# A change to a kernel

A Trainium2 kernel in Tile. Each change is traced through the code before it is run; then its result is given, and at the end why.

## The inputs

From the reference program:

~~~python
D_MODEL = 1024
BATCH = 1
SEQ = 256
DEPTH = 2
HEAD_DIM = 64
GDN_WIDTH = 3 * D_MODEL // 8
CONV_WIDTH = D_MODEL // 4
FOX_WIDTH = D_MODEL - GDN_WIDTH - CONV_WIDTH
MIX_WIDTH = GDN_WIDTH + CONV_WIDTH + FOX_WIDTH
GDN_HEADS = GDN_WIDTH // HEAD_DIM
FOX_HEADS = FOX_WIDTH // HEAD_DIM
GDN_SHORT_CONV = 4
GDN_CHUNK = 64
CONV_KERNEL = 31
FOX_BLOCK = 128
FFN_DENSE = ((8 * D_MODEL // 3 + 127) // 128) * 128
N_EXPERTS = 8
TOP_K = 2
FFN_EXPERT = 7 * D_MODEL // 2
MOE_BLOCK = 128
N_DENSE = (DEPTH + 1) // 2
N_MOE = DEPTH // 2
DEEPNORM_ALPHA = (2 * DEPTH) ** 0.25
DEEPNORM_BETA = (8 * DEPTH) ** -0.25
LN_EPS = 1e-5
NORM_EPS = 1e-6
IN_SIZES = (GDN_WIDTH, GDN_WIDTH, GDN_WIDTH, GDN_HEADS, GDN_HEADS, GDN_WIDTH,
            2 * CONV_WIDTH,
            FOX_WIDTH, FOX_WIDTH, FOX_WIDTH, FOX_HEADS)
IN_COLS = sum(IN_SIZES)
kernel_name = 'hybrid_gdn_conformer_fox_moe_deepnorm'
~~~

The reference program's inputs, by name, type and shape:

~~~text
x: float32 [1, 256, 1024]
w_in: float32 [2, 1024, 3218]
mix_scale: float32 [2, 1024]
w_out: float32 [2, 1024, 1024]
gdn_conv_w: float32 [2, 4, 1152]
gdn_a_log: float32 [2, 6]
gdn_dt_bias: float32 [2, 6]
gdn_norm_w: float32 [2, 64]
cnv_dw_w: float32 [2, 31, 256]
cnv_dw_b: float32 [2, 256]
cnv_ln_g: float32 [2, 256]
cnv_ln_b: float32 [2, 256]
fox_f_bias: float32 [2, 6]
ln_mix_g: float32 [2, 1024]
ln_mix_b: float32 [2, 1024]
ln_ffn_g: float32 [2, 1024]
ln_ffn_b: float32 [2, 1024]
ffn_w1: float32 [1, 1024, 2816]
ffn_w3: float32 [1, 1024, 2816]
ffn_w2: float32 [1, 2816, 1024]
moe_router: float32 [1, 1024, 8]
moe_w1: float32 [1, 8, 1024, 3584]
moe_w3: float32 [1, 8, 1024, 3584]
moe_w2: float32 [1, 8, 3584, 1024]
~~~

## The kernel

This version passes the check below. Parts that the changes do not touch are left out, as marked.

~~~python
from contextlib import ExitStack, nullcontext
import concourse.bass as bass
import concourse.tile as tile
from concourse import mybir
from concourse._compat import with_exitstack
F32 = mybir.dt.float32
F32R = mybir.dt.float32r
I32 = mybir.dt.int32
AF = mybir.ActivationFunctionType
OP = mybir.AluOpType
AX = mybir.AxisListType
PSUM = bass.MemoryType.PSUM
D = 1024
SEQ = 256
NB = 2
HD = 64
H = 6
# ... lines 18 to 23 stand in the diff
ORDER = 'TQVGFKkRCab'
TURNS = [None] + [0] * 21
FFN_DENSE = 2816
FFN_EXPERT = 3584
NE = 8
ALPHA = 4.0 ** 0.25
LN_EPS = 1e-5
NORM_EPS = 1e-6
BIG = 1.0e30
C_Q, C_K, C_V, C_DEC, C_GATE, C_GLU = 0, 384, 768, 1152, 1164, 1548
C_FQ, C_FK, C_FV = 2060, 2444, 2828
R_C4, R_C31, R_CB, R_LG, R_LB, R_MS, R_NW, R_ROWS = 0, 36, 98, 100, 102, 104, 112, 113
@with_exitstack
def tile_hybrid_decoder(ctx: ExitStack, tc: tile.TileContext, x_in, w_in, mix_scale, w_out, gdn_conv_w,
                        gdn_a_log, gdn_dt_bias, gdn_norm_w, cnv_dw_w, cnv_dw_b, cnv_ln_g, cnv_ln_b,
                        fox_f_bias, ln_mix_g, ln_mix_b, ln_ffn_g, ln_ffn_b, ffn_w1, ffn_w3, ffn_w2,
                        moe_router, moe_w1, moe_w3, moe_w2, out, stop=None):
    nc = tc.nc
    V, S, G, T = nc.vector, nc.scalar, nc.gpsimd, nc.tensor
    cst = ctx.enter_context(tc.tile_pool(name="cst", bufs=1))
    wp = {"more": None, "n": 0,
          "base": ctx.enter_context(tc.tile_pool(name="wgt", bufs=1, side="right", reuse_waits="tile"))}
    WB = (3, 2, 2)
    def more_weights(name):
        stack = ctx.enter_context(ExitStack())
        wp["more"] = stack.enter_context(tc.tile_pool(name=name, bufs=1, side="right", reuse_waits="tile"))
        wp["stack"] = stack
    def fewer_weights():
        wp["stack"].close()
        wp["more"] = None
    iot = cst.tile([128, 128], F32, name="iot")
    G.iota(iot, pattern=[[1, 128]], base=0, channel_multiplier=-1, allow_small_or_imprecise_dtypes=True)
    ident = cst.tile([128, 128], F32, name="ident")
    V.tensor_scalar(ident, iot, 0.0, None, op0=OP.is_equal)
    upper = cst.tile([128, 128], F32, name="upper")
    V.tensor_scalar(upper, iot, 0.0, None, op0=OP.is_ge)
    supper = cst.tile([128, 128], F32, name="supper")
    V.tensor_scalar(supper, iot, 0.0, None, op0=OP.is_gt)
    ones = cst.tile([128, 128], F32, name="ones")
    V.memset(ones, 1.0)
    bd = cst.tile([128, 128], F32, name="bd")
    V.memset(bd, 0.0)
    V.memset(bd[:64, :64], 1.0)
    V.memset(bd[64:, 64:], 1.0)
    ubd = cst.tile([128, 128], F32, name="ubd")
    V.tensor_mul(ubd, upper, bd)
    tmp_stack = ctx.enter_context(ExitStack())
    tmp = tmp_stack.enter_context(tc.tile_pool(name="tmp", bufs=1, side="right"))
    jp = tmp.tile([128, 64], F32, name="jp")
    up64 = cst.tile([128, 64], F32, name="up64")
    id64 = cst.tile([128, 64], F32, name="id64")
    msk_dt = cst.tile([128, 64], F32, name="msk_dt")
    for p in range(2):
        V.tensor_copy(jp[64 * p:64 * p + 64], iot[64 * p:64 * p + 64, 64 * p:64 * p + 64])
    V.tensor_scalar(up64, jp, 0.0, None, op0=OP.is_ge)
    V.tensor_scalar(id64, jp, 0.0, None, op0=OP.is_equal)
    V.tensor_scalar(msk_dt, up64, 2.0 * BIG, -BIG, op0=OP.mult, op1=OP.add)
    ci = tmp.tile([128, 64], I32, name="ci")
    ri = tmp.tile([128, 64], I32, name="ri")
    G.iota(ci, pattern=[[1, 64]], base=0, channel_multiplier=0)
    G.iota(ri, pattern=[[0, 64]], base=0, channel_multiplier=1)
    V.tensor_scalar(ri, ri, 63, None, op0=OP.bitwise_and)
    V.tensor_tensor(ri, ri, ci, op=OP.bitwise_xor)
    xr = tmp.tile([128, 64], F32, name="xr")
    V.tensor_copy(xr, ri)
    xlo_ = tmp.tile([128, 64], F32, name="xlo_")
    V.tensor_scalar(xlo_, jp, 0.0, None, op0=OP.is_lt)
    V.tensor_mul(xlo_, xlo_, xr)
    lvl = []
    for k in range(6):
        m = cst.tile([128, 64], F32, name=f"lvl{k}")
        V.tensor_scalar(m, xlo_, float(2 ** (k + 1)), None, op0=OP.is_lt)
        V.scalar_tensor_tensor(m, xlo_, float(2 ** k), m, op0=OP.is_ge, op1=OP.mult)
        lvl.append(m)
    lvl0t = cst.tile([128, 64], F32, name="lvl0t")
    V.tensor_scalar(lvl0t, jp, 0.0, None, op0=OP.is_gt)
    V.tensor_mul(lvl0t, lvl0t, xr)
    V.tensor_scalar(lvl0t, lvl0t, 1.0, None, op0=OP.is_equal)
    tmp_stack.close()
    fmask = cst.tile([128, 384], F32, name="fmask")
    V.tensor_scalar(fmask[:, 0:128], iot, 0.0, BIG, op0=OP.is_gt, op1=OP.mult)
    V.memset(fmask[:, 128:256], 0.0)
    V.tensor_copy(fmask[:, 256:384], fmask[:, 0:128])
    mhalf = cst.tile([128, 16], F32, name="mhalf")
    V.memset(mhalf, -0.5)
    xt = cst.tile([128, NB, D], F32, name="xt")
    for b in range(NB):
        nc.sync.dma_start(xt[:, b, :], x_in[0, b * 128:(b + 1) * 128, :])
    par, small = [], []
    for l in range(2):
        pt = cst.tile([128, 128], F32, name=f"par{l}")
        sm = cst.tile([128, 18], F32, name=f"small{l}")
        par.append(pt)
        small.append(sm)
    rt = cst.tile([128, 8, NE], F32, name="rt")
    def load_params(l, q):
        rows = cst.tile([R_ROWS, 128], F32, name="rows", tag="rows", bufs=1)
        q.dma_start(rows[R_C4:R_C31], gdn_conv_w[l].rearrange("k (i c) -> (k i) c", c=128))
        for i, t in enumerate((gdn_a_log, gdn_dt_bias, fox_f_bias)):
            q.dma_start(small[l][:, 6 * i:6 * i + 6],
                        bass.AP(tensor=t.tensor, offset=t.offset + l * H, ap=[[0, 128], [1, H]]))
        q.dma_start(rows[R_C31:R_CB], cnv_dw_w[l].rearrange("k (i c) -> (k i) c", c=128))
        q.dma_start(rows[R_CB:R_LG], cnv_dw_b[l].rearrange("(i c) -> i c", c=128))
        q.dma_start(rows[R_LG:R_LB], cnv_ln_g[l].rearrange("(i c) -> i c", c=128))
        q.dma_start(rows[R_LB:R_MS], cnv_ln_b[l].rearrange("(i c) -> i c", c=128))
        q.dma_start(rows[R_MS:R_NW], mix_scale[l].rearrange("(i c) -> i c", c=128))
        for s in range(2):
            q.dma_start(rows[R_NW:R_ROWS, 64 * s:64 * s + 64], gdn_norm_w[l].rearrange("(o c) -> o c", o=1))
        return rows
    def turn_params(l, rows, p):
        T.transpose(p[:, :R_ROWS], rows, ident[:R_ROWS, :R_ROWS])
        V.tensor_copy(par[l][:, :R_ROWS], p[:, :R_ROWS])
        V.tensor_scalar(par[l][:, R_MS:R_MS + 3], par[l][:, R_MS:R_MS + 3], par[l][:, R_NW:R_NW + 1], None,
                        op0=OP.mult)
        V.tensor_scalar(par[l][:, R_C31:R_CB], par[l][:, R_C31:R_CB], 0.5, None, op0=OP.mult)
        S.activation(small[l][:, 0:6], small[l][:, 0:6], AF.Exp)
        V.tensor_scalar(small[l][:, 0:6], small[l][:, 0:6], -1.0, None, op0=OP.mult)
    def bcast_row(dst, src_row):
        nc.gpsimd.dma_start(dst, bass.AP(tensor=src_row.tensor, offset=src_row.offset, ap=[[0, 128], [1, D]]))
    rows_ = [load_params(0, nc.scalar), None]
# ... lines 144 to 160 stand in the diff
            T.matmul(o, a[0], b[0], start=first and i == 0, stop=False)
            if wide:
                T.matmul(o, a[1], b[0], start=False, stop=False)
            else:
                T.matmul(o, a[0], b[1], start=False, stop=False)
        for i, (a, b) in enumerate(terms):
            if wide:
                T.matmul(o, a[0], b[1], start=False, stop=last and i == n - 1)
            else:
                T.matmul(o, a[1], b[0], start=False, stop=last and i == n - 1)
    def rsqrt_small(dst, src, n, eps, scale, pool):
        V.tensor_scalar(dst, src, scale, eps, op0=OP.mult, op1=OP.add)
        G.tensor_tensor(dst, dst, mhalf[:, :n], op=OP.pow)
    xhl = [cst.tile([128, 8, SEQ], F32R, name=n) for n in ("xth", "xtl")]
    def transpose_x(b, mk):
        for g in range(2):
            p = mk()
            for j in range(4):
                k = 4 * g + j
                T.transpose(p[:, j * 128:(j + 1) * 128], xt[:, b, k * 128:(k + 1) * 128], ident)
            pv = p.rearrange("p (j t) -> p j t", j=4)
            hi = xhl[0][:, 4 * g:4 * g + 4, b * 128:(b + 1) * 128]
            lo = xhl[1][:, 4 * g:4 * g + 4, b * 128:(b + 1) * 128]
            S.activation(hi, pv, AF.Copy)
            V.tensor_sub(lo, pv, hi.bitcast(F32))
    def layer_norm_block(b, y, gam, bet, lp):
        xb = xt[:, b, :]
        r = lp.tile([128, D], F32, name="lnr", tag="lnr", bufs=2) if y else xb
        for h, yy in enumerate(y or ()):
            V.scalar_tensor_tensor(r[:, 512 * h:512 * h + 512], xb[:, 512 * h:512 * h + 512], ALPHA, yy,
                                   op0=OP.mult, op1=OP.add)
        st = lp.tile([128, 2, 6], F32, name="lnst", tag="lnst", bufs=2)
        for h in range(2):
            V.bn_stats(st[:, h, :], r[:, 512 * h:512 * h + 512])
        mv = lp.tile([128, 2], F32, name="lnmv", tag="lnmv", bufs=2)
        V.bn_aggr(mv, st)
        rs = lp.tile([128, 1], F32, name="lnrs", tag="lnrs", bufs=2)
        rsqrt_small(rs, mv[:, 1:2], 1, LN_EPS, 1.0, lp)
        V.scalar_tensor_tensor(r, r, mv[:, 0:1], gam, op0=OP.subtract, op1=OP.mult)
        V.scalar_tensor_tensor(xb, r, rs, bet, op0=OP.mult, op1=OP.add)
    def store_x(src):
        for b in range(NB):
            nc.sync.dma_start(out[0, b * 128:(b + 1) * 128, :], src[:, b, :])
    def mixer(l):
        W = w_in[l].rearrange("(j p) c -> p j c", p=128)
        P = par[l]
        if wp["more"]:
            fewer_weights()
        with ExitStack() as es:
            mp = es.enter_context(tc.tile_pool(name=f"mixed{l}", bufs=1, reuse_waits="tile"))
            ps = es.enter_context(tc.tile_pool(name=f"mps{l}", bufs=1, space=PSUM, reuse_waits="tile"))
            inner = es.enter_context(ExitStack())
            gp = inner.enter_context(tc.tile_pool(name=f"mix{l}", bufs=1, reuse_waits="tile"))
# ... lines 214 to 223 left out
            mix = [mp.tile([128, 8, SEQ], F32R, name=n, tag=n) for n in ("mxh", "mxl")]
            def put_mixed(i, t, src, f):
                hi, lo = mix[0][:, i, t], mix[1][:, i, t]
                S.activation(hi, src, AF.Copy, scale=f)
                V.scalar_tensor_tensor(lo, src, f, hi.bitcast(F32), op0=OP.mult, op1=OP.subtract)
            turns = []
            def in_turn():
                k = turns.pop(0) if turns else None
                return nullcontext() if k is None else tc.issue_after(chain[min(k, len(chain) - 1)])
            def proj_tiles(c0, n, use):
                i = 0
                while i < n:
                    k = min(2, n - i)
                    w = load(W[:, :, c0 + 128 * i:c0 + 128 * (i + k)], 8, 128 * k)
                    for a in range(k):
                        p = pj()
                        with in_turn():
                            mm3(p[:, :SEQ], [((w[0][:, j, a * 128:a * 128 + 128], w[1][:, j, a * 128:a * 128 + 128]),
                                              (xhl[0][:, j, :], xhl[1][:, j, :])) for j in range(8)],
                                True, True, False)
                        use(i + a, p[:, :SEQ])
                    i += k
            def proj_tok(c0, n, use):
                w = load(W[:, :, c0:c0 + n], 8, n)
                for b in range(NB):
                    p = pj()
                    t = slice(b * 128, b * 128 + 128)
                    with in_turn():
                        mm3(p[:, :n], [((xhl[0][:, j, t], xhl[1][:, j, t]), (w[0][:, j, :], w[1][:, j, :]))
# ... lines 253 to 255 left out
            gs = gp.tile([128, NB, GW], F32, name="gs")
            def use_dz(b, p):
                V.tensor_copy(dz[:, b, :], p[:, 0:12])
                S.activation(gs[:, b, 0:244], p[:, 12:256], AF.Silu)
            proj_tok(C_DEC, 256, use_dz)
            sm = small[l]
            def softplus(dst, z, n):
                e = gp.tile([128, NB, 6], F32, name="spe", tag="spe", bufs=2)
                V.scalar_tensor_tensor(e, z, -1.0, z, op0=OP.mult, op1=OP.min)
                S.activation(e, e, AF.Exp)
                S.activation(e, e, AF.Ln, bias=1.0)
                V.scalar_tensor_tensor(dst, z, 0.0, e, op0=OP.max, op1=OP.add)
            gg = gp.tile([128, NB, H], F32, name="gg")
            V.tensor_add(dz[:, :, 0:6], dz[:, :, 0:6], sm[:, None, 6:12].to_broadcast([128, NB, H]))
            softplus(gg, dz[:, :, 0:6], 6)
            V.tensor_mul(gg, gg, sm[:, None, 0:6].to_broadcast([128, NB, H]))
            bet = gp.tile([128, NB, H], F32, name="bet")
            S.activation(bet, dz[:, :, 6:12], AF.Exp, scale=-1.0)
# ... lines 274 to 277 left out
            for b in range(NB):
                T.matmul(pg[:, 12 * b:12 * b + 6], ubd, gg[:, b, :], start=True, stop=True)
                T.matmul(pg[:, 12 * b + 6:12 * b + 12], bd, gg[:, b, :], start=True, stop=True)
            V.tensor_copy(gcs.rearrange("p b k h -> p (b k h)"), pg[:, :24])
            egc = gp.tile([128, NB, H], F32, name="egc")
            S.activation(egc, gcs[:, :, 0, :], AF.Exp)
            egd = gp.tile([128, NB, H], F32, name="egd")
            V.tensor_sub(egd, gcs[:, :, 1, :], gcs[:, :, 0, :])
            S.activation(egd, egd, AF.Exp)
            egl = gp.tile([128, 4, 3], F32, name="egl")
            pg = g1()
            for b in range(NB):
                for p in range(2):
                    for hp in range(2):
                        T.matmul(pg[64 * hp:64 * hp + 64, 3 * (2 * b + p):3 * (2 * b + p) + 3],
                                 bd[:, 64 * p:64 * p + 64], gg[:, b, hp::2], start=True, stop=True)
            S.activation(egl.rearrange("p c i -> p (c i)"), pg[:, :12], AF.Exp)
            DT = []
            for b in range(NB):
                r = gp.tile([128, H, 64], F32, name="drow", tag="sc", bufs=4)
                G.tensor_mul(r, up64[:, None, :].to_broadcast([128, H, 64]),
                             gg[:, b, :, None].to_broadcast([128, H, 64]))
                p = g1()
                T.matmul(p[:, :384], bd, r.rearrange("p h c -> p (h c)"), start=True, stop=True)
                d = gp.tile([128, H, 64], F32, name="dt", tag="dt", bufs=2)
                V.tensor_sub(d, p[:, :384].rearrange("p (h c) -> p h c", h=H),
                             gcs[:, b, 0, :, None].to_broadcast([128, H, 64]))
                V.tensor_tensor(d, d, msk_dt[:, None, :].to_broadcast([128, H, 64]), op=OP.min)
                S.activation(d, d, AF.Exp)
                DT.append(d)
            def short_conv(g, keep):
                def use(i, p):
                    ch = 3 * g + i
                    cv = gp.tile([128, SEQ], F32, name="cv", tag="cv", bufs=6)
                    c = R_C4 + 27 + ch
                    S.activation(cv, p, AF.Copy, scale=P[:, c:c + 1])
# ... lines 314 to 357 left out
            for b in range(NB):
# ... lines 359 to 362 left out
                kn = scaled(kt[b], rk[b], "kn", "sc", 4)
# ... lines 364 to 372 left out
            def in_chunk(b, left, name):
                p = g1(), g1()
                for h in range(H):
                    hp, i = h % 2, h // 2
                    hs = slice(64 * hp, 64 * hp + 64)
# ... lines 378 to 497 left out
            def fox_heads(tiles):
                for i in tiles:
# ... lines 500 to 505 left out
                    for hp in range(2):
                        h = 2 * i + hp
                        hs = slice(64 * hp, 64 * hp + 64)
# ... lines 509 to 526 left out
                        pt = f1()
# ... lines 528 to 541 left out
            def recurrence():
# ... lines 543 to 562 left out
                for b in range(NB):
# ... lines 564 to 566 left out
                    for c in range(2):
# ... lines 568 to 571 left out
                        else:
                            pve, pvo = g1(), g1()
                            for h in range(H):
                                hp, i = h % 2, h // 2
                                hs = slice(64 * hp, 64 * hp + 64)
# ... lines 577 to 582 left out
                            for h in range(H):
                                hp, i = h % 2, h // 2
                                hs = slice(64 * hp, 64 * hp + 64)
# ... lines 586 to 590 left out
                        if n < 3:
# ... lines 592 to 600 left out
                            else:
                                V.tensor_mul(sn, ST, egl[:, n, :, None].to_broadcast([128, 3, 64]))
# ... lines 603 to 611 left out
                    OA.append(o)
            steps = dict(R=recurrence, Q=queries, V=values, G=glu, C=long_conv, F=fox_values, K=lambda: fox_qk(0, 2),
# ... lines 614 to 617 left out
            for b in range(NB):
                sq = gp.tile([128, H, HD], F32, name="osq", tag="sc", bufs=4)
                S.activation(sq, OA[b], AF.Square)
# ... lines 621 to 624 left out
                V.tensor_mul(og, OA[b], gs[:, b, :].rearrange("p (h d) -> p h d", h=H))
# ... lines 626 to 628 left out
                for i in range(3):
                    T.transpose(p[:, 128 * i:128 * i + 128], ov[:, 128 * i:128 * i + 128], ident)
                    put_mixed(i, slice(128 * b, 128 * b + 128), p[:, 128 * i:128 * i + 128],
                              P[:, R_MS + i:R_MS + 1 + i])
            for b in range(NB):
                p = f1()
                for i in range(2):
                    T.transpose(p[:, 128 * i:128 * i + 128], ca[:, i, b * 128:b * 128 + 128], ident)
                st = gp.tile([128, 6], F32, name="cst", tag="cst", bufs=2)
# ... lines 638 to 645 left out
                for i in range(2):
                    T.transpose(p[:, 128 * i:128 * i + 128], cn[:, 128 * i:128 * i + 128], ident)
                m = gp.tile([128, 2, 128], F32, name="mb", tag="mb", bufs=2)
                for i in range(2):
                    S.activation(m[:, i, :], p[:, 128 * i:128 * i + 128], AF.Silu,
                                 bias=P[:, R_LB + i:R_LB + i + 1], scale=P[:, R_LG + i:R_LG + i + 1])
                    put_mixed(3 + i, slice(128 * b, 128 * b + 128), m[:, i, :], P[:, R_MS + 3 + i:R_MS + 4 + i])
            inner.close()
            more_weights(f"more{l}")
            gp = es.enter_context(tc.tile_pool(name=f"ln{l}", bufs=1, reuse_waits="tile"))
            gam = gp.tile([128, D], F32, name="gam")
            bta = gp.tile([128, D], F32, name="bta")
            bcast_row(gam, ln_mix_g[l])
            bcast_row(bta, ln_mix_b[l])
            WO = w_out[l].rearrange("(k p) d -> p k d", p=128)
            py = [[pj(), pj()], [g1(), g1()]]
            wo = [load(WO[:, 2 * k:2 * k + 2, :], 2, D, ("base", "more")[k // 2]) for k in range(4)]
            for b in range(NB):
                t = slice(b * 128, b * 128 + 128)
                for k, (hi, lo) in enumerate(wo):
                    for hf in range(2):
                        cc = slice(512 * hf, 512 * hf + 512)
                        mm3(py[b][hf], [((mix[0][:, 2 * k + q, t], mix[1][:, 2 * k + q, t]),
                                         (hi[:, q, cc], lo[:, q, cc])) for q in range(2)], k == 0, k == 3, True)
                layer_norm_block(b, py[b], gam, bta, gp)
# ... lines 671 to 674 left out
    xh, xl = [t.rearrange("p a b -> p (a b)").rearrange("p (b d) -> p b d", b=NB) for t in xhl]
    logits = cst.tile([128, NB, NE], F32, name="logits")
    def route(b, mk, lp):
        xT = lp.tile([128, 8, 128], F32, name="xT", tag="xT", bufs=2)
        for g in range(2):
            p = mk()
            for j in range(4):
                k = 4 * g + j
                T.transpose(p[:, 128 * j:128 * j + 128], xt[:, b, 128 * k:128 * k + 128], ident)
            pv = p.rearrange("p (j t) -> p j t", j=4)
            if g == 0:
                S.activation(xT[:, 0:4, :], pv, AF.Copy)
# ... lines 687 to 689 left out
        for j in range(8):
            T.matmul(p[:, :NE], xT[:, j, :], rt[:, j, :], start=(j == 0), stop=(j == 7))
        V.tensor_copy(logits[:, b, :], p[:, :NE])
        split(xt[:, b, :], xh[:, b, :], xl[:, b, :])
    def dense_ffn(l):
        li = l // 2
        W1 = ffn_w1[li].rearrange("(j p) f -> p j f", p=128)
        W3 = ffn_w3[li].rearrange("(j p) f -> p j f", p=128)
        W2 = ffn_w2[li].rearrange("(k p) d -> p k d", p=128)
        with ExitStack() as es:
            gp = es.enter_context(tc.tile_pool(name="ffn", bufs=1, reuse_waits="tile"))
            ps = es.enter_context(tc.tile_pool(name="fps", bufs=1, space=PSUM, reuse_waits="tile"))
            gam = gp.tile([128, D], F32, name="gam")
            bta = gp.tile([128, D], F32, name="bta")
            bcast_row(gam, ln_ffn_g[l])
            bcast_row(bta, ln_ffn_b[l])
            py = [[ps.tile([128, 512], F32, name="py", tag="py", bufs=4) for hf in range(2)] for b in range(NB)]
            nf = FFN_DENSE // 128
            def down(w2, hs, g, bs=range(NB)):
                for b in bs:
                    t = slice(b * 128, b * 128 + 128)
                    for hf in range(2):
                        cc = slice(512 * hf, 512 * hf + 512)
                        mm3(py[b][hf], [((hh[:, t], hl[:, t]), (w2[0][:, a, cc], w2[1][:, a, cc]))
                                        for a, (hh, hl) in enumerate(hs)], g == 0, g == nf // 2 - 1, True)
            pend = None
            for g in range(nf // 2):
                w1 = load(W1[:, :, 256 * g:256 * g + 256], 8, 256)
                w3 = load(W3[:, :, 256 * g:256 * g + 256], 8, 256)
                hs = []
                for a in range(2):
                    ph = ps.tile([128, 2, SEQ], F32, name="ph", tag="ph", bufs=4)
                    for m, w in ((0, w1), (1, w3)):
                        mm3(ph[:, m, :], [((w[0][:, j, a * 128:a * 128 + 128], w[1][:, j, a * 128:a * 128 + 128]),
                                           (xhl[0][:, j, :], xhl[1][:, j, :])) for j in range(8)], True, True, False)
                    h = gp.tile([128, SEQ], F32, name="h", tag="h", bufs=3)
                    S.activation(h, ph[:, 0, :], AF.Silu)
                    V.tensor_mul(h, h, ph[:, 1, :])
                    hh = gp.tile([128, SEQ], F32R, name="hh", tag="hh", bufs=5)
                    hl = gp.tile([128, SEQ], F32R, name="hl", tag="hl", bufs=5)
                    split(h, hh, hl)
                    hs.append((hh, hl))
                if pend and g < nf // 2 - 1:
                    down(*pend)
                    pend = None
                w2 = load(W2[:, 2 * g:2 * g + 2, :], 2, D)
                last, pend = pend, (w2, hs, g)
            for b in range(NB):
                for pd in (last, pend):
                    down(*pd, [b])
                layer_norm_block(b, py[b], gam, bta, gp)
                transpose_x(b, lambda: ps.tile([128, 512], F32, name="pxT", tag="ph", bufs=4))
    def moe(l):
        li = l // 2
        with ExitStack() as es:
            gp = es.enter_context(tc.tile_pool(name="moe", bufs=1, reuse_waits="tile"))
            ps = es.enter_context(tc.tile_pool(name="eps", bufs=1, space=PSUM, reuse_waits="tile"))
            def t1():
# ... lines 748 to 757 stand in the diff
            G.iota(later, pattern=[[1, NE], [-1, NE]], base=0, channel_multiplier=0,
                   allow_small_or_imprecise_dtypes=True)
            V.tensor_scalar(later, later, 0.0, None, op0=OP.is_gt)
            e_idx = gp.tile([128, NE], F32, name="e_idx")
            G.iota(e_idx, pattern=[[1, NE]], base=0, channel_multiplier=0, allow_small_or_imprecise_dtypes=True)
            sq = [128, NE, NE]
            def ranks(dst, v, n):
                sh = [128, n, NE, NE]
                other = v[:, :, None, :].to_broadcast(sh)
                own = v[:, :, :, None].to_broadcast(sh)
# ... lines 768 to 771 left out
                V.tensor_mul(eq, eq, later[:, None].to_broadcast(sh))
                V.tensor_add(gt, gt, eq)
                V.tensor_reduce(dst, gt, axis=AX.X, op=OP.add)
            rank = gp.tile([128, NB, NE], F32, name="rank")
            ranks(rank, logits, NB)
            V.tensor_scalar(sel, rank, 2.0, None, op0=OP.is_lt)
            p = t1()
            T.matmul(p[:, 0:NE], supper, sel[:, 0, :], start=True, stop=True)
            T.matmul(p[:, NE:2 * NE], ones, sel[:, 0, :], start=True, stop=False)
            T.matmul(p[:, NE:2 * NE], supper, sel[:, 1, :], start=False, stop=True)
            T.matmul(p[:, 2 * NE:3 * NE], ones, sel[:, 0, :], start=True, stop=False)
            T.matmul(p[:, 2 * NE:3 * NE], ones, sel[:, 1, :], start=False, stop=True)
            pos = gp.tile([128, NB, NE], F32, name="pos")
            V.scalar_tensor_tensor(pos, p[:, :2 * NE].rearrange("p (b e) -> p b e", b=NB), 1.0, sel,
                                   op0=OP.add, op1=OP.mult)
            V.tensor_scalar(pos, pos, -1.0, None, op0=OP.add)
            cnt = gp.tile([128, NE], F32, name="cnt")
            V.tensor_copy(cnt, p[:, 2 * NE:3 * NE])
            slots = gp.tile([128, SEQ], F32, name="slots")
            G.iota(slots, pattern=[[1, SEQ]], base=0, channel_multiplier=0, allow_small_or_imprecise_dtypes=True)
            posj = gp.tile([128, NB, NE], F32, name="posj")
            gatej = gp.tile([128, NB, NE], F32, name="gatej")
            def gather(k, g, pos=posj):
                oh = gp.tile([128, NB, 128], F32R, name="oh", tag="oh", bufs=2)
                for b in range(NB):
                    V.tensor_scalar(oh[:, b, :], slots[:, 128 * g:128 * g + 128], pos[:, b, k:k + 1], None,
                                    op0=OP.is_equal)
                pt = t1()
                for b in range(NB):
# ... lines 801 to 809 stand in the diff
                            kk = 4 * q + j
# ... lines 811 to 819 stand in the diff
                    cc = slice(512 * hf, 512 * hf + 512)
                    yh = gp.tile([128, 512], F32R, name="yh", tag="yh", bufs=2)
                    yl = gp.tile([128, 512], F32R, name="yl", tag="yl", bufs=2)
                    split(gr["y"][hf], yh, yl)
                    for b in range(NB):
                        p = t1()
                        T.matmul(p, gr["ohT"][:, b, :], yh, start=True, stop=False)
                        T.matmul(p, gr["ohT"][:, b, :], yl, start=False, stop=True)
                        V.scalar_tensor_tensor(xt[:, b, cc], p, gatej[:, b, k:k + 1], xt[:, b, cc],
                                               op0=OP.mult, op1=OP.add)
# ... lines 830 to 888 stand in the diff
            V.tensor_sub(gate, logits, mx[:, :, 0:1].to_broadcast([128, NB, NE]))
            S.activation(gate, gate, AF.Exp)
            V.tensor_mul(gate, gate, sel)
            V.tensor_reduce(mx[:, :, 1:2], gate, axis=AX.X, op=OP.add)
            V.reciprocal(mx[:, :, 1:2], mx[:, :, 1:2])
            V.tensor_mul(gate, gate, mx[:, :, 1:2].to_broadcast([128, NB, NE]))
            for b in range(NB):
                S.activation(xt[:, b, :], xt[:, b, :], AF.Copy, scale=ALPHA)
            key = gp.tile([128, 1, NE], F32, name="key")
            V.tensor_copy(key[:, 0, :], cnt)
            V.memset(key[:, :, 0:1], 1.0e6)
            erank = gp.tile([128, 1, NE], F32, name="erank")
            ranks(erank, key, 1)
            job = gp.tile(sq, F32, name="job")
            V.tensor_tensor(job, erank.to_broadcast(sq), e_idx[:, :, None].to_broadcast(sq),
                            op=OP.is_equal)
            by = gp.tile(sq, F32, name="by")
            def by_job(dst, v):
                V.tensor_mul(by, job, v[:, None, :].to_broadcast(sq))
                V.tensor_reduce(dst, by, axis=AX.X, op=OP.add)
            order = gp.tile([128, 2 * NE + 1], F32, name="order")
            by_job(order[:, 0:NE], e_idx)
            for b in range(NB):
                by_job(posj[:, b, :], pos[:, b, :])
                by_job(gatej[:, b, :], gate[:, b, :])
            by_job(order[:, NE:2 * NE], cnt)
            V.tensor_tensor(order[:, 2 * NE:], order[:, NE:NE + 1], order[:, NE + 2:NE + 3], op=OP.max)
            V.tensor_tensor(order[:, 2 * NE:], order[:, 2 * NE:], order[:, NE + 3:NE + 4], op=OP.max)
            order_i = gp.tile([128, 2 * NE + 1], I32, name="order_i")
# ... lines 918 to 932 stand in the diff
        return store_x(xt)
    rows_[1] = load_params(1, nc.gpsimd)
    dense_ffn(0)
    if stop == "ffn0":
        return store_x(xt)
    mixer(1)
    if stop == "mix1":
        return store_x(xt)
    moe(1)
    store_x(xt)
_INS = ['x', 'w_in', 'mix_scale', 'w_out', 'gdn_conv_w', 'gdn_a_log', 'gdn_dt_bias', 'gdn_norm_w', 'cnv_dw_w',
        'cnv_dw_b', 'cnv_ln_g', 'cnv_ln_b', 'fox_f_bias', 'ln_mix_g', 'ln_mix_b', 'ln_ffn_g', 'ln_ffn_b',
        'ffn_w1', 'ffn_w3', 'ffn_w2', 'moe_router', 'moe_w1', 'moe_w3', 'moe_w2']
_OUTS = [((1, 256, 1024), 'float32')]
def kernel(**inputs):
    import numpy as _np
    import concourse.bacc as _bacc
    import concourse.tile as _tile
    from concourse import mybir as _mybir
    from concourse.bass_utils import run_bass_kernel_spmd as _run
    nc = _bacc.Bacc("TRN2", target_bir_lowering=False, num_devices=1)
    arrays, args = {}, []
    for name in _INS:
        a = _np.ascontiguousarray(inputs[name])
        arrays[f"in_{name}_dram"] = a
        args.append(nc.dram_tensor(f"in_{name}_dram", a.shape, _mybir.dt.from_np(a.dtype), kind="ExternalInput").ap())
    for i, (shape, dtype) in enumerate(_OUTS):
        dt = _mybir.dt.from_np(_np.dtype(dtype))
        args.append(nc.dram_tensor(f"out_{i}_dram", shape, dt, kind="ExternalOutput").ap())
    with _tile.TileContext(nc, schedule_with_timeline_sim=True) as tc:
        tile_hybrid_decoder(tc, *args)
    r = _run(nc, [arrays], core_ids=[0])
    return r.results[0]["out_0_dram"]
~~~

## The check

Each version is built for the chip and then run in the instruction-level simulator with its race detector on. The run must end, and the outputs must be finite and agree with the reference within bounds. A version can fail by a data race, a semaphore race, a deadlock, NaN or inf, wrong values, a read of memory that it has not written, or a refusal by the build. The simulator fills memory that was never written with NaN and refuses most reads of bytes that still belong to an earlier tile. Tile gives a tile its slot at its first write; tiles of one tag take their slots in the order in which the code first writes them, while other ready work may be reordered; a deadlock over slots is found when the kernel is built.

## Change 1, to the kernel above

~~~diff
--- before.py
+++ after.py
@@ -18,6 +18,7 @@
 GW = 384
 CW = 256
 CK = 31
+HB = 3
 POOL_TAPS = 8
 PB = dict(pj=2, g1=3, f1=3)
 PL, PO = 'pj', 'g1'
@@ -144,17 +145,24 @@
     def split(src, hi, lo):
         S.activation(hi, src, AF.Copy)
         V.tensor_sub(lo, src, hi.bitcast(F32))
-    def load(src, a, b, which=None):
+    def stage(src, a, b, which=None):
         if which is None:
             which = ("base", "more")[wp["n"] % 2] if wp["more"] else "base"
             wp["n"] += 1
-        t = []
-        for name, n, dt in zip(("w", "whi", "wlo"), WB, (F32, F32R, F32R)):
-            x = wp[which].tile([128, 2048], dt, name=name, tag=name, bufs=n)
-            t.append(x[:, :a * b].rearrange("p (a b) -> p a b", a=a))
-        nc.sync.dma_start(t[0], src)
-        split(*t)
-        return t[1:]
+        t = wp[which].tile([128, 2048], F32, name="w", tag="w", bufs=WB[0])
+        t = t[:, :a * b].rearrange("p (a b) -> p a b", a=a)
+        nc.sync.dma_start(t, src)
+        return which, t
+    def parts(staged):
+        which, w = staged
+        r = []
+        for name, n in (("whi", WB[1]), ("wlo", WB[2])):
+            t = wp[which].tile([128, 2048], F32R, name=name, tag=name, bufs=n)
+            r.append(t[:, :w.shape[1] * w.shape[2]].rearrange("p (a b) -> p a b", a=w.shape[1]))
+        split(w, *r)
+        return r
+    def load(*args):
+        return parts(stage(*args))
     def mm3(o, terms, first, last, wide):
         n = len(terms)
         for i, (a, b) in enumerate(terms):
@@ -748,10 +756,6 @@
                 return ps.tile([128, 512], F32, name="t1", tag="t1", bufs=2)
             def t2():
                 return ps.tile([128, 512], F32, name="ph", tag="ph", bufs=2)
-            gam = gp.tile([128, D], F32, name="gam")
-            bta = gp.tile([128, D], F32, name="bta")
-            bcast_row(gam, ln_ffn_g[l])
-            bcast_row(bta, ln_ffn_b[l])
             sel = gp.tile([128, NB, NE], F32, name="sel")
             gate = gp.tile([128, NB, NE], F32, name="gate")
             later = gp.tile([128, NE, NE], F32, name="later")
@@ -801,9 +805,8 @@
                     T.transpose(pt[:, 128 * b:128 * b + 128], oh[:, b, :].bitcast(F32), ident)
                 ohT = gp.tile([128, NB, 128], F32R, name="ohT", tag="ohT", bufs=3)
                 V.tensor_copy(ohT, pt[:, :256].rearrange("p (b t) -> p b t", b=NB))
-                xg = []
-                for src, nm in ((xh, "xgh"), (xl, "xgl")):
-                    d = gp.tile([128, 8, 128], F32R, name=nm, tag=nm, bufs=3)
+                xg = gp.tile([128, 8, 2, 128], F32R, name="xg", tag="xg", bufs=3)
+                for i, src in enumerate((xh, xl)):
                     for q in range(2):
                         p = t1()
                         for j in range(4):
@@ -811,9 +814,34 @@
                             for b in range(NB):
                                 T.matmul(p[:, 128 * j:128 * j + 128], src[:, b, 128 * kk:128 * kk + 128],
                                          oh[:, b, :], start=(b == 0), stop=(b == NB - 1))
-                        S.activation(d[:, 4 * q:4 * q + 4, :], p.rearrange("p (j t) -> p j t", j=4), AF.Copy)
-                    xg.append(d)
-                return {"k": k, "x": xg, "ohT": ohT}
+                        S.activation(xg[:, 4 * q:4 * q + 4, i, :], p.rearrange("p (j t) -> p j t", j=4), AF.Copy)
+                return {"k": k, "x": xg, "oh": oh, "ohT": ohT, "packed": False}
+            def pack(gr):
+                oh = gp.tile([128, NB, 2, 64], F32, name="oh2")
+                V.tensor_copy(oh, gr["oh"][:, :, None, 0:64].bitcast(F32).to_broadcast([128, NB, 2, 64]))
+                x = gp.tile([128, 8, 2, 64], F32R, name="xp")
+                V.tensor_copy(x, gr["x"][:, :, :, 0:64])
+                pt = t1()
+                for b in range(NB):
+                    T.transpose(pt[:, 128 * b:128 * b + 128], oh[:, b].rearrange("p s t -> p (s t)"), ident)
+                ohT = gp.tile([128, NB, 128], F32R, name="ohT", tag="ohT", bufs=3)
+                V.tensor_copy(ohT, pt[:, :256].rearrange("p (b t) -> p b t", b=NB))
+                return dict(gr, x=x, ohT=ohT, packed=True)
+            def flat(a):
+                return a.rearrange("p s t -> p (s t)")
+            def mm_packed(o, terms, first, last):
+                n = len(terms)
+                for i, (a, b) in enumerate(terms[:-1]):
+                    T.matmul(o, flat(a), b[0], start=first and i == 0, stop=False)
+                for a, b in terms:
+                    T.matmul(o[:64], a[:, 0, :], b[1], start=False, stop=False)
+                a, b = terms[-1]
+                T.matmul(o, flat(a), b[0], start=first and n == 1, stop=last)
+            def sum_parts(p, name):
+                t = gp.tile([64, 256], F32, name=name, tag=name, bufs=1)
+                S.activation(t, p[64:], AF.Copy)
+                V.tensor_add(t, t, p[:64])
+                return t
             def scatter(gr):
                 k = gr["k"]
                 for hf in range(2):
@@ -830,59 +858,93 @@
             def rows(w, e):
                 w = w[li, e:e + 1] if isinstance(e, int) else w[li, bass.ds(e, 1)]
                 return w.rearrange("o (j p) f -> p (o j) f", p=128)
-            def first(gs, W, f0):
+            def first(gs, W, f0, get):
                 n = 512 // len(gs)
                 p = t2()
                 k = 8 // (3 - len(gs))
                 for j in range(0, 8, k):
-                    hi, lo = load(W[:, j:j + k, f0:f0 + n], k, n)
+                    hi, lo = get(W[:, j:j + k, f0:f0 + n], k, n)
                     for i, gr in enumerate(gs):
-                        mm3(p[:, n * i:n * i + n], [((gr["x"][0][:, j + q, :], gr["x"][1][:, j + q, :]),
-                                                     (hi[:, q, :], lo[:, q, :])) for q in range(k)],
-                            j == 0, j + k == 8, True)
+                        o, x = p[:, n * i:n * i + n], gr["x"]
+                        if gr["packed"]:
+                            mm_packed(o, [(x[:, j + q], (hi[:, q, :], lo[:, q, :])) for q in range(k)],
+                                      j == 0, j + k == 8)
+                        else:
+                            mm3(o, [((x[:, j + q, 0, :], x[:, j + q, 1, :]), (hi[:, q, :], lo[:, q, :]))
+                                    for q in range(k)], j == 0, j + k == 8, True)
                 return p
-            def second(gs, hT, W2, k0, start, stop):
+            def second(gs, hT, W2, k0, start, stop, get):
                 nt = 4 // len(gs)
                 if start:
                     for gr in gs:
                         gr["y"] = [ps.tile([128, 512], F32, name="py", tag="py", bufs=4) for hf in range(2)]
                 for q in range(0, nt, 2):
-                    hi, lo = load(W2[:, k0 + q:k0 + q + 2, :], 2, D)
-                    for i, gr in enumerate(gs):
-                        ts = [slice((i * nt + q + k) * 128, (i * nt + q + k) * 128 + 128) for k in range(2)]
+                    hi, lo = get(W2[:, k0 + q:k0 + q + 2, :], 2, D)
+                    for gr, ht in zip(gs, hT):
                         for hf in range(2):
                             cc = slice(512 * hf, 512 * hf + 512)
-                            mm3(gr["y"][hf], [((hT[0][:, t], hT[1][:, t]), (hi[:, k, cc], lo[:, k, cc]))
-                                              for k, t in enumerate(ts)], start and q == 0, stop and q + 2 == nt, True)
+                            w = [(hi[:, k, cc], lo[:, k, cc]) for k in range(2)]
+                            if gr["packed"]:
+                                mm_packed(gr["y"][hf], [(ht[:, q + k], w[k]) for k in range(2)],
+                                          start and q == 0, stop and q + 2 == nt)
+                            else:
+                                mm3(gr["y"][hf], [((ht[:, 0, q + k, :], ht[:, 1, q + k, :]), w[k]) for k in range(2)],
+                                    start and q == 0, stop and q + 2 == nt, True)
                 if stop:
                     for gr in gs:
                         scatter(gr)
-            def run(jobs, groups=None):
-                pend = nxt = None
-                groups = groups or [gather(jobs[0][1], g) for g in jobs[0][2]]
-                for i, (e, k, gs) in enumerate(jobs):
-                    W1, W3, W2 = rows(moe_w1, e), rows(moe_w3, e), rows(moe_w2, e)
-                    n = 512 // len(gs)
-                    nf = FFN_EXPERT // n
-                    for f in range(nf):
-                        p1 = first(groups, W1, n * f)
-                        p3 = first(groups, W3, n * f)
+            def expert(e, groups, pend, get, ahead=None):
+                W1, W3, W2 = rows(moe_w1, e), rows(moe_w3, e), rows(moe_w2, e)
+                n = 512 // len(groups)
+                m = n // 128
+                nf = FFN_EXPERT // n
+                made = None
+                for f in range(nf):
+                    p1 = first(groups, W1, n * f, get)
+                    p3 = first(groups, W3, n * f, get)
+                    hs = []
+                    for i, gr in enumerate(groups):
+                        a, b, w = p1[:, n * i:n * i + n], p3[:, n * i:n * i + n], 128
+                        if gr["packed"]:
+                            a, b, w = sum_parts(a, "pa"), sum_parts(b, "pb"), 64
                         h = gp.tile([128, 512], F32, name="h", tag="h", bufs=2)
-                        S.activation(h, p1, AF.Silu)
-                        V.tensor_mul(h, h, p3)
-                        if pend:
-                            second(*pend)
+                        h = h[:w, :n]
+                        S.activation(h, a, AF.Silu)
+                        V.tensor_mul(h, h, b)
+                        hs.append(h)
+                    if pend:
+                        second(*pend)
+                    hT = []
+                    ht = gp.tile([128, 1024], F32R, name="hT", tag="hT", bufs=2)
+                    for i, (gr, h) in enumerate(zip(groups, hs)):
+                        w = h.shape[0]
                         pt = t1()
-                        for q in range(4):
-                            T.transpose(pt[:, 128 * q:128 * q + 128], h[:, 128 * q:128 * q + 128], ident)
-                        hh = gp.tile([128, 512], F32R, name="hh", tag="hh", bufs=2)
-                        hl = gp.tile([128, 512], F32R, name="hl", tag="hl", bufs=2)
-                        split(pt, hh, hl)
-                        pend = (groups, (hh, hl), W2, n // 128 * f, f == 0, f == nf - 1)
-                        if f == nf - 3 and i + 1 < len(jobs):
-                            nxt = [gather(jobs[i + 1][1], g) for g in jobs[i + 1][2]]
-                    groups = nxt
-                second(*pend)
+                        for q in range(m):
+                            T.transpose(pt[:, w * q:w * q + w], h[:, 128 * q:128 * q + 128], ident[:w, :w])
+                        t = ht[:, 512 * i:512 * i + 2 * w * m]
+                        src = pt[:, :w * m].rearrange("p (q t) -> p q t", q=m)
+                        if gr["packed"]:
+                            t = t.rearrange("p (q s t) -> p q s t", q=m, s=2)
+                            split(src, t[:, :, 0, :], t[:, :, 1, :])
+                        else:
+                            t = t.rearrange("p (s q t) -> p s q t", q=m, s=2)
+                            split(src, t[:, 0], t[:, 1])
+                        hT.append(t)
+                    pend = (groups, hT, W2, m * f, f == 0, f == nf - 1, get)
+                    if f == nf - 3 and ahead:
+                        made = ahead()
+                return pend, made
+            def run(ks, g, groups=None, ahead=None):
+                pend, nxt = None, groups or [gather(ks[0], g)]
+                for k, kn in zip(ks, ks[1:] + [None]):
+                    pend, nxt = expert(experts[k], nxt, pend, load,
+                                       ahead if kn is None else lambda: [gather(kn, g)])
+                return pend, nxt
+            def whole_job(groups, staged, ready):
+                ready, staged = list(ready), list(staged)
+                def get(*src):
+                    return ready.pop(0) if ready else parts(staged.pop(0)) if staged else load(*src)
+                second(*expert(experts[1], groups, None, get)[0])
             first_job = gather(0, 0, pos)
             mx = gp.tile([128, NB, 2], F32, name="mx")
             V.tensor_reduce(mx[:, :, 0:1], logits, axis=AX.X, op=OP.max)
@@ -918,15 +980,30 @@
             V.tensor_copy(order_i, order)
             over = nc.values_load(order_i[0:1, 2 * NE:2 * NE + 1], min_val=0, max_val=SEQ,
                                   skip_runtime_bounds_check_because="a count of 256 tokens")
+            many = nc.values_load(order_i[0:1, NE + 1:NE + 2], min_val=0, max_val=SEQ,
+                                  skip_runtime_bounds_check_because="a count of 256 tokens")
             experts = [0] + [nc.values_load(order_i[0:1, k:k + 1], engines=[mybir.EngineType.SP], min_val=0,
                                             max_val=NE - 1,
                                             skip_runtime_bounds_check_because="a rank of 8 experts")
                              for k in range(1, NE)]
-            run([(experts[k], k, [0, 1] if k == 1 else [0]) for k in range(NE)], [first_job])
+            pend, big = run([k for k in range(NE) if k != 1], 0, [first_job], lambda: [gather(1, 0), gather(1, 1)])
+            W1, W3, W2 = [rows(w, experts[1]) for w in (moe_w1, moe_w3, moe_w2)]
+            soon = [W1[:, :, 0:256], W3[:, :, 0:256], W1[:, :, 256:512], W3[:, :, 256:512], W2[:, 0:2, :],
+                    W1[:, :, 512:768]]
+            staged = [stage(w, w.shape[1], w.shape[2]) for w in soon]
+            ready = [parts(t) for t in staged[:4]]
+            second(*pend)
+            gb = gp.tile([128, 2, D], F32, name="gb", tag="xg", bufs=3)
+            bcast_row(gb[:, 0, :], ln_ffn_g[l])
+            bcast_row(gb[:, 1, :], ln_ffn_b[l])
+            with tc.If(many < 193) as few:
+                whole_job([big[0], pack(big[1])], staged[4:], ready)
+            with few.Else():
+                whole_job(big, staged[4:], ready)
             with tc.If(over > 128):
-                run([(experts[k], k, [1]) for k in (0, 2, 3)])
+                second(*run([0, 2, 3], 1)[0])
             for b in range(NB):
-                layer_norm_block(b, None, gam, bta, gp)
+                layer_norm_block(b, None, gb[:, 0, :], gb[:, 1, :], gp)
     nc.gpsimd.dma_start(rt, moe_router[0].rearrange("(j p) e -> p j e", p=128))
     mixer(0)
     if stop == "mix0":
~~~

### Trace

1. The hunks, in order.
- `HB = 3`: a new constant.
- `load` becomes `stage` (tag `w`, `WB[0]`) plus `parts` (tags `whi`, `wlo`, `WB[1]`, `WB[2]`).
- `gam`/`bta` go from the start of `moe`.
- `gather`: `xgh`/`xgl` become one `xg` [128,8,2,128], bufs 3.
- New `pack`, `flat`, `mm_packed`, `sum_parts`: tiles `oh2`, `xp`, `pa`, `pb`, a further `ohT`.
- `first`/`second` take `get`; `run` splits into `expert`, `run`, `whole_job`; `hh`/`hl` become `hT` [128,1024], bufs 2.
- Tail: a second count `many`, job 1 moved last, six staged weights, four split early, `second(*pend)`, `gb` in tag `xg`, then an If/Else and the overflow If.

2. `HB`. No added line reads it. `parts` uses `zip`-like pairs `("whi", WB[1]), ("wlo", WB[2])`, with `WB = (3, 2, 2)`. So each weight pool has 3 `w`, 2 `whi` and 2 `wlo` slots.

3. `stage`/`parts` as plain `load`. The tile is sliced to a*b and viewed as (a b); `w.shape[1] * w.shape[2]` gives back a*b. For (4, 512), (8, 256) and (2, 1024) that is 2048. The DMA writes all of `w` before `split` reads it. Used as `load`, the order of tiles per tag is as before.

4. Space. `xg` is 8*2*128*4 = 8 KiB, three times, equal to the old pair at 4 KiB each, three times. `hT` is 4 KiB twice, equal to `hh`+`hl` at 2 KiB, twice each. Added: `oh2` 1 KiB, `xp` 4 KiB, `pa` and `pb` 1 KiB each, 7 KiB in all. Removed: `gam`/`bta`, 8 KiB. `gb` is 2*1024*4 = 8 KiB inside an `xg` slot. The total shrinks by about 1 KiB, so room is not at issue.

5. `mm_packed`. For 64 tokens the stationary operand has hi in columns 0-63 and lo in 64-127. `flat(a)` by w-hi gives hi*hi in rows 0-63 and lo*hi in rows 64-127; `o[:64]` by w-lo adds hi*lo. Do the two groups' starts in one bank spoil each other? The Trainium skill's PSUM page says a first matmul clears the has-written bits of the whole bank over its quadrants. With two groups, `k = 8 // (3 - 2)` = 8, so the `j` loop makes one trip and group 0 is finished before group 1 starts. No partial sum remains to be lost. The `py` tiles are one bank each.

6. `sum_parts` copies `p[64:]` to a 64-partition SBUF tile, then VectorE adds `p[:64]`: one PSUM input and one SBUF input, both at partition 0. The PSUM page's limit of one PSUM tensor input is kept. `h[:64, :256]` is fully written before its two transposes with `ident[:64, :64]`. `t` has 2*64*2 = 256 columns, all filled by `split`. In the unpacked case 2*128*2 = 512, so two groups fill 1024, and one group with m = 4 fills 1024 too.

7. The order of staged weights. `whole_job` asks for W1 f=0, W3 f=0, W1 f=1, W3 f=1, then W2 rows 0:2 (nt = 2, q = 0), then W1 f=2. `soon` lists exactly that. Values agree in both branches, since the lists are copied per call.

8. Slots at the tail. After mixer 1, `more_weights` leaves `more1` open, and the printed code closes it only at the start of a mixer, so `wp["more"]` is set in `moe`. Six stages alternate: three `w` in base, three in more. These fit 3 slots each once earlier weights are split. `ready = [parts(t) for t in staged[:4]]` then makes two `whi` and two `wlo` in base and the same in more. The staged 0-3 `w` tiles are free after their splits.

9. Next in the code is `second(*pend)`. Does it need weights? `pend` is (groups, hT, W2, 4*6, False, True, load) for the last single-group job, k = 7. There `nt = 4 // 1 = 4`, so q = 0 and 2: two calls `get(W2[:, k0 + q:k0 + q + 2, :], 2, D)`, with `get` = `load`. The `w` slots are available: staged 0-3 gave back two per pool. Then `parts` wants a `whi` in whichever pool is next, and the other pool for the second.

10. Who holds `whi` there? With bufs 2, both base slots belong to two of the `ready` tiles and both more slots to the other two. Each was first written earlier in code order than the tile in `second`. Their last readers are the matmuls of `first`, reached through `ready.pop(0)` in `whole_job`, inside `with tc.If(many < 193)` or its Else. So the third `whi` of a pool waits for a matmul inside the conditional.

11. Could the conditional run before `second(*pend)`, which would free the slots? The block is scheduled as a unit, and it depends on the pending work. Job 7 holds two `py` banks of four; its `scatter` in `second(*pend)` is what releases them. In `whole_job` two groups need four `py` tiles, two of which wait for that release. Its own scatter also accumulates into `xt` after job 7's. And `pack` writes an `ohT`, the fourth after the ones of job 7, big[0] and big[1] in bufs 3, so it waits for job 7's scatter.

12. Could reordering inside the tag help, with the `ready` splits after job 7's W2? First writes of one tag follow code order, and `ready` is built before `second(*pend)`. So the cycle stands: job 7's last two W2 loads wait for slots of `ready`; `ready` waits for the If; the If waits for job 7's scatter, which follows those loads. With three `whi`/`wlo` slots a pool, one would have been free for each load; with two, none is.

13. Remaining places. `gb` takes the fourth `xg` after job 7, big[0] and big[1]; job 7's `xg` was last read by `first`, so it gets that slot. Both halves are written before `layer_norm_block` reads them. In the overflow block, at most two `xg` are live beside `gb`, which fits. The staged tiles 4 and 5 hold `w` until the branch, leaving two `w` slots per pool, enough.

14. Weighing. Arithmetic, space and the list order close. The slot cycle over `whi`/`wlo` at `second(*pend)` does not depend on data or timing, and it is met when the kernel is built. The forecast is a deadlock.

Verdict before the run: it deadlocks (chance of passing: 4 in 100).

### Result

The version deadlocked.

~~~text
DeadlockException: Deadlock detected!
Tile whi_13169 (needed by I-13171, InstActivation from kernel.py::146) is waiting for a slot of tag 'whi' (without tag= or offset=, a tile's tag is its name) of pool 'more1' (bufs=2); all of that tag's slots are held by whi_13151, whi_13159.
Tile whi_13187 (needed by I-13189, InstActivation from kernel.py::146) is waiting for a slot of tag 'whi' (without tag= or offset=, a tile's tag is its name) of pool 'wgt' (bufs=2); all of that tag's slots are held by whi_13155, whi_13163.
If the tiles on a line above must be live at the same time, raise bufs= for their tag or give some of them another tag.
  line 1039, in kernel: with _tile.TileContext(nc, schedule_with_timeline_sim=True) as tc:
~~~

## Trying a fix

Steps 10 and 12 found this. whi_13169 (more1) and whi_13187 (wgt) are the two loads of second(*pend); whi_13151, whi_13159 and whi_13155, whi_13163 are the four ready tiles. The repair must leave one whi/wlo slot per pool unheld, so only two weights are split early.

~~~diff
--- before.py
+++ after.py
@@ -992,5 +992,5 @@
                     W1[:, :, 512:768]]
             staged = [stage(w, w.shape[1], w.shape[2]) for w in soon]
-            ready = [parts(t) for t in staged[:4]]
+            ready = [parts(t) for t in staged[:2]]
             second(*pend)
             gb = gp.tile([128, 2, D], F32, name="gb", tag="xg", bufs=3)
@@ -998,7 +998,7 @@
             bcast_row(gb[:, 1, :], ln_ffn_b[l])
             with tc.If(many < 193) as few:
-                whole_job([big[0], pack(big[1])], staged[4:], ready)
+                whole_job([big[0], pack(big[1])], staged[2:], ready)
             with few.Else():
-                whole_job(big, staged[4:], ready)
+                whole_job(big, staged[2:], ready)
             with tc.If(over > 128):
                 second(*run([0, 2, 3], 1)[0])
~~~

Each pool now holds one ready pair of two and two staged w tiles of three, so each load of second(*pend) finds a slot. Even if tiles read by both branches stay held until the Else ends, one w, whi and wlo slot per pool remains to be reused. Space and the order of weights are unchanged. The remaining risk is a fault hidden so far in the packed path or the conditional. Chance of passing: 86 in 100.

The patched version deadlocked.

~~~text
DeadlockException: Deadlock detected!
Tile xg_17505 (needed by I-17496, BassTileConditionalBlock from kernel.py::1003) is waiting for a slot of tag 'xg' (without tag= or offset=, a tile's tag is its name) of pool 'moe' (bufs=3); only 1 of that tag's slots is held (by gb_13219), but this control-flow block can't start until as many are free as its body uses.
If the tiles on a line above must be live at the same time, raise bufs= for their tag or give some of them another tag.
  line 1039, in kernel: with _tile.TileContext(nc, schedule_with_timeline_sim=True) as tc:
~~~

### A second try, on top of the first

The first fault is gone: no whi tile waits any more, and a fault that it hid now shows. Line 1003, counted back from line 1039, is with tc.If(over > 128). Its run([0, 2, 3], 1) gathers three times, so its body writes three tiles of tag xg, whose bufs is 3. The change writes gb in that tag before the block, and layer_norm_block reads it after the block. So gb_13219 keeps one slot, two are free, and xg_17505 stands for the block that likely wants all three; step 13 counted live tiles instead. The block waits for gb and gb for readers behind the block. The repair must keep the tag empty across the block. Writing gb after it does so without the 8 KiB that a separate tag would add.

~~~diff
--- before.py
+++ after.py
@@ -994,7 +994,4 @@
             ready = [parts(t) for t in staged[:2]]
             second(*pend)
-            gb = gp.tile([128, 2, D], F32, name="gb", tag="xg", bufs=3)
-            bcast_row(gb[:, 0, :], ln_ffn_g[l])
-            bcast_row(gb[:, 1, :], ln_ffn_b[l])
             with tc.If(many < 193) as few:
                 whole_job([big[0], pack(big[1])], staged[2:], ready)
@@ -1003,4 +1000,7 @@
             with tc.If(over > 128):
                 second(*run([0, 2, 3], 1)[0])
+            gb = gp.tile([128, 2, D], F32, name="gb", tag="xg", bufs=3)
+            bcast_row(gb[:, 0, :], ln_ffn_g[l])
+            bcast_row(gb[:, 1, :], ln_ffn_b[l])
             for b in range(NB):
                 layer_norm_block(b, None, gb[:, 0, :], gb[:, 1, :], gp)
~~~

At the overflow block no xg tile from before is needed any more: job 7 and the If/Else are done with theirs, so all three slots can be free. gb then takes a slot after the block, and both halves are written before layer_norm_block reads them. No tile grows, so space is unchanged. What remains is the simulator's verdict on the packed matmuls and both conditionals, which neither build has reached. Chance of passing: 88 in 100.

The patched version passed the check.

The run confirms that keeping `gb` out of tag `xg` until the overflow block is over closes the second deadlock; the first fix had closed the first. The patch cures the fault for the check and was not run on a chip. It gives up the early broadcast of `gb` and two early splits. The second try's "must keep the tag empty" is too strong: `bufs=4`, if 8 KiB fit, would leave three slots.

## Why change 1 failed

The rule for the first fault comes from the message and the code: a tile that must live until a conditional holds its slot against every load of its tag and pool that is written after the tile and before the conditional, also against loads on which the conditional depends. Before the change, `first` and `second` in `moe` called `load` for each weight right before the matmuls that read it, so `moe` kept no split weight over other loads.

The second fault has its own rule, given by the second message: where no tile of a tag that its body uses is written before the block, as here for `xg`, a control-flow block cannot start until as many slots of the tag are free as its body uses. The count of tiles live at one time, which step 13 took, does not settle that. A tile written before the block and read only after it lowers the free count all the while. Before the change `gam` and `bta` stood outside tag `xg`, so the overflow block met no such holder.

On a chip. The build stops while the instructions are being ordered, so no program exists and nothing reaches a chip.

The trace in hindsight. Steps 8 to 12 decided the first run: two `ready` tiles in each pool, two loads in `second(*pend)`, and a conditional that waits for job 7's scatter. Step 8 took `more1` to be still open from the printed lines alone; the message bears it out.

Step 13 was wrong about `gb`. It found that two live `xg` tiles beside `gb` fit in the overflow block, but the block was refused with two slots free. That fault shows only once the first is gone.

The failing version was never simulated. The patched version keeps `pack`, `mm_packed` and `sum_parts` and passes, but its simulation bears on them only as far as the check's inputs enter the branch that uses them; the results do not say which branch ran.

To carry over. When weights are staged and split ahead of a conditional, count the slots per tag and pool that their tiles hold until the conditional reads them. Then check that every load written between, on which the conditional depends, still finds a free slot. For a tile that is written before a control-flow block and read after it, count the slots that the block's body uses, not only the tiles live at one time.
